# A change to a kernel

A Trainium2 kernel in raw Bass. Each change is traced through the code before it is run; then its result is given, and at the end why.

## The inputs

From the reference program:

~~~python
D_MODEL = 1024
BATCH = 1
SEQ = 1024
DEPTH = 1
DEC_BATCH = 8
DEC_SEQ = 8
PAST_LEN = 1024
PAGE_SIZE = 128
ATT_HEADS = 8
HEAD_DIM = 64
ATT_W = ATT_HEADS * HEAD_DIM
CONV_W = D_MODEL // 2
CONV_K = 3
POOL_WINDOWS = (2, 4, 8, 16)
POOL_GROUPS = len(POOL_WINDOWS)
POOL_GW = D_MODEL // 8
POOL_W = POOL_GROUPS * POOL_GW
POOL_STATE = max(POOL_WINDOWS) - 1
N_BRANCH = 3
FF = -(-8 * D_MODEL // (3 * 256)) * 256
Q_BLOCK = 128
ALPHA = (2 * DEPTH) ** 0.25
BETA = (8 * DEPTH) ** -0.25
LN_EPS = 1e-5
FORGET_BIAS = 3.0
OFF_Q = 0
OFF_K = OFF_Q + ATT_W
OFF_V = OFF_K + ATT_W
OFF_F = OFF_V + ATT_W
OFF_CB = OFF_F + ATT_HEADS
OFF_CC = OFF_CB + CONV_W
OFF_CH = OFF_CC + CONV_W
OFF_P = OFF_CH + CONV_W
OFF_G = OFF_P + POOL_W
IN_W = OFF_G + N_BRANCH * D_MODEL
kernel_name = "hybrid_conv_pool_forgetting_attn_decoder_step"
~~~

The reference program's inputs, by name, type and shape:

~~~text
x_prompt: float32 [1, 1024, 1024]
x_sample: float32 [8, 8, 1024]
cache_k: float32 [1, 80, 128, 8, 64]
cache_v: float32 [1, 80, 128, 8, 64]
cache_logf: float32 [1, 80, 128, 8]
state_conv: float32 [1, 8, 2, 512]
state_pool: float32 [1, 8, 15, 512]
page_table: int32 [8, 8]
c_prompt: float32 [1, 1024]
c_sample: float32 [8, 1024]
ada_w: float32 [1, 1024, 6144]
ada_b: float32 [1, 6144]
w_in: float32 [1, 1024, 6664]
b_forget: float32 [1, 8]
conv_w: float32 [1, 3, 512]
pool_w: float32 [1, 4, 128, 128]
pool_scale: float32 [1, 512]
w_br_attn: float32 [1, 512, 1024]
w_br_conv: float32 [1, 512, 1024]
w_br_pool: float32 [1, 512, 1024]
w_o: float32 [1, 1024, 1024]
ln1_g: float32 [1, 1024]
ln1_b: float32 [1, 1024]
w_gate_up: float32 [1, 1024, 5632]
w_down: float32 [1, 2816, 1024]
ln2_g: float32 [1, 1024]
ln2_b: float32 [1, 1024]
~~~

## The kernel

This version passes the check below. Parts that the changes do not touch are left out, as marked.

~~~python
from contextlib import ExitStack
import numpy as np
import concourse.bass as bass
from concourse import mybir
F32 = mybir.dt.float32
F32R = mybir.dt.float32r
I32 = mybir.dt.int32
ALU = mybir.AluOpType
ACT = mybir.ActivationFunctionType
P = 128
D = 1024
KD = D // P
NP = 1024
QT = NP // P
DB, DS = 8, 8
NS = DB * DS
T = 1092
TU = NP + NS
CH = T // 3
SC = NP - 2 * CH
H, HD = 8, 64
HP = H // 2
# ... lines 23 to 28 stand in the diff
PST = 15
LEAD = 16
FF = 2816
FFIT = FF // (2 * P)
OFF_Q, OFF_K, OFF_V, OFF_F = 0, HALF, 2 * HALF, 3 * HALF
OFF_CB = OFF_F + H
OFF_CC, OFF_CH, OFF_P, OFF_G = (OFF_CB + i * HALF for i in (1, 2, 3, 4))
ALPHA = 2 ** 0.25
EPS = 1e-5
NEG = -1.0e30
# ... lines 39 to 45 left out
NTILE = 2 * QT
# ... lines 47 to 51 left out
class Links:
# ... lines 53 to 58 left out
    def enter(self, turn, per):
        self.base, self.per, self.off, self.n = self.n, per, turn * per + self.n, 0
# ... lines 61 to 63 left out
def build(nc, a, out):
    with ExitStack() as ctx:
# ... lines 66 to 69 left out
        base = (nc.sbuf_base - size + 31) // 32 * 32
# ... lines 71 to 78 left out
        HSZ, MSZ = 4 * 2 * KD * T, 4 * KD * T
# ... lines 80 to 82 left out
        keep = Region(r_w, base + size - r_w)
        raw = [keep(f"raw{i}", [P, 8, P]) for i in range(RING)]
        whi = [keep(f"whi{i}", [P, 8, P], F32R) for i in range(RING)]
        wlo = [keep(f"wlo{i}", [P, 8, P], F32R) for i in range(RING)]
        ident = keep("ident", [P, P])
        identr = keep("identr", [P, P], F32R)
        maskr = keep("maskr", [P, P], F32R)
        mod = keep("mod", [P, 6 * KD, NCOND])
        vecs = keep("vecs", [P, NVEC])
        q_s = keep("q_s", [P, HP, NS])
        k_s = keep("k_s", [P, HP, NS])
        pst = keep("pst", [P, NT, DB * PST])
        cst = keep("cst", [P, NT, DB * 2])
        recip = keep("recip", [P, LEAD])
        zeros = keep("zeros", [P, 16])
        ones = keep("ones", [P, 1])
        eps = keep("eps", [P, 1])
# ... lines 100 to 111 stand in the diff
        merged = Region(r_m, MSZ)("merged", [P, KD, T])
        ahi = Region(r_a, MSZ // 2)("ahi", [P, NT, T], F32R)
        alo = Region(r_a + MSZ // 2, MSZ // 2)("alo", [P, NT, T], F32R)
        R = Region(r_h, HSZ)
        xtok = R("xtok", [P, QT + 1, D])
        c9 = R("c9", [NCOND, D])
        c9s = R("c9s", [NCOND, D])
        vtab = R("vtab", [NVEC, P])
# ... lines 120 to 126 stand in the diff
        ct = R("ct", [P, KD, 32])
        tail = 4 * NPG * DB * H
        S = Region(r_end - tail, tail)
        lfpast = S("lfpast", [P, NPG, DB, H])
        xt = Region(r_m, MSZ)("xt", [P, KD, T])
        R = Region(r_s + 4 * 2 * NP, r_end - tail - r_s - 4 * 2 * NP)
        S = Region(R.off, R.end - R.off)
        ht = [S("ht0", [P, T]), S("ht1", [P, T])]
        z8, nl8, e8 = R("z8", [H, T]), R("nl8", [H, T]), R("e8", [H, T])
        lfall = R("lfall", [NS, LK])
        dsamp = R("dsamp", [NS, LK])
        lfo = R("lfo", [P, QT, H])
        lfs = R("lfs", [NS, H])
        R = Region(r_m, MSZ)
        qhi, qlo = R("qhi", [P, T], F32R), R("qlo", [P, T], F32R)
        khi, klo = R("khi", [P, T], F32R), R("klo", [P, T], F32R)
        kv = R("kv", [P, T])
        vhi, vlo = R("vhi", [P, QT, P], F32R), R("vlo", [P, QT, P], F32R)
        S = Region(r_s, r_end - tail - r_s)
        decay = S("decay", [P, 2, NP])
        tok = R("tok", [P, QT + 1, P])
        pthi = [S(f"pthi{i}", [P, 4, 2, P], F32R) for i in range(2)]
        ptlo = [S(f"ptlo{i}", [P, 4, 2, P], F32R) for i in range(2)]
        prob = [S("prob0", [P, NP]), S("prob1", [P, NP])]
        R = Region(r_m, MSZ)
        kpage = R("kpage", [P, NPG, HALF])
# ... lines 153 to 162 stand in the diff
        S = Region(r_s, r_end - r_s)
        cc = S("cc", [P, T])
        u = S("u", [P, 2 + T])
        us = S("us", [P, DB, 2 + DS])
        yc = S("yc", [P, T])
        ulast = S("ulast", [P, 18])
        utok = S("utok", [18, P])
        S = Region(r_s, r_end - r_s)
        pb = S("pb", [P, LEAD + T])
        w1, w2 = S("w1", [P, LEAD + NP]), S("w2", [P, LEAD + NP])
        ps0, ps1, ps2 = (S(f"ps{i}", [P, DB, LEAD + DS]) for i in range(3))
        yp = S("yp", [P, T])
        ptok = S("ptok", [NS, 2, P])
        S = Region(r_s, r_end - r_s)
# ... lines 177 to 181 left out
        S = Region(r_s, r_end - r_s)
# ... lines 183 to 185 left out
        R = Region(r_h, HSZ)
# ... lines 187 to 192 left out
        psA, psB = pst_("psA", [P, 3, 512]), pst_("psB", [P, 3, 512])
# ... lines 194 to 199 left out
        def flat(ps):
            return ps[:, :, :].rearrange("p a b -> p (a b)")
# ... lines 202 to 205 left out
        nd_s = scratch("nd_s", [NS, LK])
# ... lines 207 to 238 left out
        def modrow_copy(act, j):
# ... lines 240 to 242 left out
            nc.scalar.copy(modrow[:, j % 2, :], mi[j % 2][:, 0:P]).then_inc(s["modrow_done"], 1)
        def mod_chunk(dve, j):
            dve.wait_ge(s["mod_tr"], j + 1)
            nc.vector.tensor_tensor(mod[:, 4 * j:4 * j + 4, :],
                                    mi[j % 2][:, P:2 * P].rearrange("p (a b) -> p a b", a=4)[:, :, 0:NCOND],
                                    vecs[:, V_ADA + 4 * j:V_ADA + 4 * j + 4, None].to_broadcast([P, 4, NCOND]),
                                    ALU.add).then_inc(s["mod_done"], 1)
        def apart(eng):
            eng.sem_inc(s["idle"], 1)
        def page_loads(eng, b, buf, name, loaded, pages=range(NPG)):
            for g in pages:
                page = eng.value_load(ptab[0:1, bass.ds(b * NPG + g, 1)], min_val=0, max_val=a[name].shape[1] - 1)
                eng.dma_start(buf[:, g, :], a[name][0, bass.ds(page, 1)].rearrange("o p h d -> p (o h d)")).then_inc(loaded, 16)
        def forget_loads(eng, b, loaded):
            for g in range(NPG):
                page = eng.value_load(ptab[0:1, bass.ds(b * NPG + g, 1)], min_val=0, max_val=a["cache_logf"].shape[1] - 1)
                eng.dma_start(lfpast[:, g, bass.ds(b, 1), :],
                              a["cache_logf"][0, bass.ds(page, 1), :, :].rearrange("o p h -> p o h")).then_inc(loaded, 16)
        block = ctx.enter_context(nc.Block())
        @block.sync
        def _(sp):
            def wunit(u, slot, src, shape=None):
# ... lines 265 to 271 left out
                sp.dma_start(dst, src).then_inc(raw_in[slot], 16)
# ... lines 273 to 284 left out
            for row, src in ((V_ADA, a["ada_b"].rearrange("o (t p) -> (o t) p", p=P)),
# ... lines 286 to 289 left out
                sp.dma_start(vtab[row:row + src.shape[0], :], src).then_inc(s["vec_in"], 16)
# ... lines 291 to 315 left out
            for b in range(DB):
                sp.dma_start(lfall[b * H:(b + 1) * H, PAST:LK], out["logf_sample"][0, b].rearrange("t h -> h t"),
# ... lines 318 to 321 left out
            sp.dma_start(nd_s, dsamp[:, :]).then_inc(s["nds_out"], 16)
            sp.dma_start(out["pool_sample"][0, :, 0:PST - DS, :], a["state_pool"][0, :, DS:PST, :]).then_inc(s["early_out"], 16)
            with sp.Fori(1, HP) as p:
                for j, off in enumerate((OFF_Q, OFF_K, OFF_V)):
                    wunit(p * 3 + (U_QKV + j), (U_QKV + j) % RING, tiles(w_in, p * P + off))
# ... lines 327 to 347 stand in the diff
            def branch_loads(u0, gate, w, first=0):
                with sp.Fori(first, 4) as i:
                    for j in range(2):
                        wunit(i * 3 + (u0 + j), (u0 + j) % RING, tiles(w_in, i * 256 + (OFF_G + gate * D + j * P)))
                    wunit(i * 3 + (u0 + 2), (u0 + 2) % RING, tiles(w, i * 256, 256), 4)
# ... lines 353 to 368 left out
            def dn_rows(u0, slot, i):
                rows = w_dn.rearrange("(i k p) n -> i p k n", k=2, p=P)
                for j in range(2):
                    src = rows[bass.ds(i, 1), :, :, j * 512:j * 512 + 512].rearrange("o p k n -> p (o k) n")
# ... lines 373 to 383 left out
            sp.dma_start(gb[:, 0, :], a["ln2_g"].to_broadcast([P, D])).then_inc(s["gb_in"], 16)
            sp.dma_start(gb[:, 1, :], a["ln2_b"].to_broadcast([P, D])).then_inc(s["gb_in"], 16)
# ... lines 386 to 396 left out
            sp.wait_ge(s["kst"], 32 * HP)
            sp.wait_ge(s["vst"], 32 * HP)
# ... lines 399 to 401 left out
        def _(pool):
            link = Links(pool, s["pool_link"])
            link(nc.gpsimd.memset(ident[:, :], 0.0))
            link(nc.gpsimd.affine_select(out=ident[:, :], in_=ident[:, :], compare_op=ALU.not_equal, fill=1.0,
                                         base=0, pattern=[[-1, P]], channel_multiplier=1))
            nc.gpsimd.tensor_copy(identr[:, :], ident[:, :]).then_inc(s["eye"], 1)
            link(nc.gpsimd.memset(fill[:, :], 0.0))
            link(nc.gpsimd.affine_select(out=fill[:, :], in_=fill[:, :], compare_op=ALU.is_ge, fill=NEG,
                                         base=0, pattern=[[-1, P]], channel_multiplier=1))
            nc.gpsimd.tensor_copy(maskr[:, :], fill[:, :]).then_inc(s["eye"], 1)
            nc.gpsimd.memset(zeros[:, :], 0.0).then_inc(s["consts"], 1)
            nc.gpsimd.memset(ones[:, :], 1.0).then_inc(s["consts"], 1)
            nc.gpsimd.memset(eps[:, :], EPS).then_inc(s["consts"], 1)
            def band(x, fill_, lo):
                return nc.gpsimd.affine_select(
                    out=x, in_=x, compare_op=ALU.is_ge, fill=fill_, base=0 if lo else DS - 1,
# ... lines 418 to 433 stand in the diff
                apart(pool)
                link(nc.gpsimd.tensor_copy(whi[slot][:, 0:n, :], raw[slot][:, 0:n, :]))
                nc.gpsimd.tensor_tensor(wlo[slot][:, 0:n, :], raw[slot][:, 0:n, :],
                                        whi[slot][:, 0:n, :].bitcast(F32), ALU.subtract).then_inc(s["w_split"], 1)
            def one(u, n=8):
                pool.wait_ge(raw_in[u % RING], 16 * (u // RING + 1))
# ... lines 440 to 442 left out
            def three(first, turns, extra=None, per=3):
                with pool.Fori(0, turns) as i:
                    link.enter(i, per)
# ... lines 446 to 475 left out
            pool.wait_ge(s["al_done"], NTILE * HP)
            pool.wait_ge(s["kst"], 32 * HP)
            pool.wait_ge(s["vst"], 32 * HP)
            nc.gpsimd.memset(qbd[:, :], 0.0).then_inc(s["qbd_zero"], 1)
# ... lines 480 to 482 left out
            def sample_values(b):
                page_loads(pool, b, vpage, "cache_v", s["vpg_in"])
                pool.dma_start(vpage[0:DS, NPG, :],
                               out["v_sample"][0, bass.ds(b, 1)].rearrange("o t h d -> t (o h d)")).then_inc(s["vnew_in"], 16)
            sample_values(0)
            with pool.Fori(1, DB) as b:
                pool.wait_ge(s["ov_done"], b)
# ... lines 490 to 497 left out
            for u_ in range(U_WO, U_FF):
                one(u_)
                k = u_ - U_WO - 3
                if 1 <= k <= 6:
# ... lines 502 to 504 left out
                    nc.gpsimd.tensor_tensor(ysum[:, :], merged[:, 0, :] if k == 1 else ysum[:, :], merged[:, k, :],
                                            ALU.add).then_inc(s["ysum_done"], 1)
            for k in range(KD):
                pool.wait_ge(s["hp_done"], KD + k + 1)
                pool.wait_ge(s["hs_done"], KD + k + 1)
                nc.gpsimd.tensor_scalar(merged[:, k, :], merged[:, k, :], aln[:, k:k + 1], aln[:, KD + k:KD + k + 1],
                                        ALU.mult, ALU.add).then_inc(s["xa_done"], 1)
# ... lines 512 to 515 left out
            for t in range(QT + 1):
# ... lines 517 to 519 left out
                nc.gpsimd.tensor_tensor(y, y, gb[0:n, 1, :], ALU.add).then_inc(s["yg_done"], 1)
        @block.scalar
        def _(act):
# ... lines 523 to 527 left out
            for g in range(1, 18, 2):
                act.wait_ge(s["x_tr"], g + 1)
                nc.scalar.copy(x_group(g), x_bank(g)).then_inc(s["x_act"], 1)
# ... lines 531 to 536 left out
            for k in range(KD):
# ... lines 538 to 543 left out
                nc.scalar.copy(hhi[:, k, :], ht[k % 2][:, :]).then_inc(s["hhi_done"], 1)
            act.wait_ge(s["lfp_tr"], 2)
            nc.scalar.copy(lfall[:, 0:PAST], flat(psB)[0:NS, 0:PAST]).then_inc(s["lfp_copied"], 1)
            act.wait_ge(s["z_done"], 1)
            link(nc.scalar.activation(e8[:, :], e8[:, :], ACT.Exp))
            nc.scalar.activation(e8[:, :], e8[:, :], ACT.Ln, bias=1.0).then_inc(s["e_done"], 1)
# ... lines 550 to 554 left out
            nc.scalar.copy(lfs[:, :], psB[0:NS, 2, P:P + H]).then_inc(s["lf_copied"], 1)
            act.wait_ge(s["lf_copied"], 1)
            act.dma_start(out["logf_sample"][0].rearrange("b t h -> (b t) h"), lfs[:, :]).then_inc(s["lfs_out"], 16)
            nc.scalar.copy(lfo[:, :, :], psB[:, 2, 0:QT * H].rearrange("p (a b) -> p a b", b=H)).then_inc(s["lf_copied"], 1)
            act.wait_ge(s["lf_copied"], 2)
            act.dma_start(out["logf_prompt"][0, 0].rearrange("(n p) h -> p n h", p=P), lfo[:, :, :]).then_inc(s["early_out"], 16)
            def token_major(p, ps, which, dram_p, dram_s, stored):
# ... lines 562 to 564 left out
                nc.scalar.copy(tok[0:NS, QT, :], ps[0:NS, 2, 0:P]).then_inc(s["tok_copied"], 1)
                act.wait_ge(s["tok_copied"], p * 2 + (which + 1))
                dp = out[dram_p][0, 0].rearrange("(n p) h d -> p n (h d)", p=P)
                act.dma_start(dp[:, :, bass.ds(p * P, P)], tok[:, 0:QT, :]).then_inc(s[stored], 16)
                ds_ = out[dram_s][0].rearrange("b t h d -> (b t) (h d)")
                act.dma_start(ds_[:, bass.ds(p * P, P)], tok[0:NS, QT, :]).then_inc(s[stored], 16)
            for first, last in ((0, 1), (1, HP)):
                with act.Fori(first, last) as p:
                    link.enter(p - first, 2)
                    act.wait_ge(s["q_done"], p + 1)
                    if first:
                        act.wait_ge(s["s_done"], p * NTILE)
                    else:
                        act.wait_ge(s["x_stored"], 16)
                    nc.scalar.activation(c3(qhi[:, :]), cols(psA), ACT.Copy, scale=HD ** -0.5).then_inc(s["qhi_done"], 1)
# ... lines 580 to 582 left out
                    if first:
                        act.wait_ge(s["mx_done"], p * NTILE)
                    else:
                        act.wait_ge(s["ndp_out"], 16)
                    for r in range(2):
                        act.dma_start(decay[:, r, :], nd_p[bass.ds(2 * p + r, 1), :].to_broadcast([P, NP])).then_inc(s["decay_in"], 16)
# ... lines 589 to 591 left out
                    nc.scalar.copy(c3(kv[:, :]), cols(psB)).then_inc(s["kv_done"], 1)
# ... lines 593 to 601 left out
                    nc.scalar.copy(c3(kv[:, :]), cols(psA)).then_inc(s["vf_done"], 1)
                    act.wait_ge(s["kst"], p * 32 + 32)
                    token_major(p, psA, 1, "v_prompt", "v_sample", "vst")
                    def exp(n):
                        w = (n // 2 + 1) * P
                        act.wait_ge(s["mx_done"], p * NTILE + (n + 1))
                        nc.scalar.activation(prob[n % 2][:, 0:w], prob[n % 2][:, 0:w], ACT.Exp, bias=negmax[:, n % 2:n % 2 + 1],
                                             accum_out=rowsum[:, n % 2:n % 2 + 1]).then_inc(s["p_done"], 1)
# ... lines 610 to 622 left out
                    def a_hi(i):
                        act.wait_ge(s["o_done"], p * QT + (i + 1))
                        for r in range(2):
                            rows = slice(HD * r, HD * r + HD)
                            nc.scalar.copy(ahi[rows, bass.ds(p, 1), i * P:(i + 1) * P],
                                           GP[i % 2][rows, 2:3, r * P:(r + 1) * P]).then_inc(s["ah_done"], 1)
# ... lines 629 to 640 left out
                link.leave(last - first)
            nc.scalar.copy(ahi[:, :, TU:T], zeros[:, :].rearrange("p (a b) -> p a b", a=NT)).then_inc(s["pad_done"], 1)
            def keys_t(b, g):
                act.wait_ge(s["kt_tr"], b * 2 * HP + (g + 1))
                nc.scalar.copy(kt_group(g), mi[0][:, :]).then_inc(s["kt_act"], 1)
            def sample(b, more):
# ... lines 647 to 659 stand in the diff
                nc.scalar.copy(ahi[:, :, bass.ds(b * DS + NP, DS)], att_s).then_inc(s["sah_done"], 1)
            for g in range(0, 2 * HP, 2):
                keys_t(0, g)
            with act.Fori(0, DB - 1) as b:
                sample(b, True)
            sample(DB - 1, False)
            def gates(j):
                with act.Fori(0, 4) as i:
                    for x, ps in (("A", psA), ("B", psB)):
# ... lines 669 to 674 left out
            with act.Fori(0, NT) as i:
                act.wait_ge(s["cc_done"], i + 1)
                nc.scalar.copy(c3(cc[:, :]), cols(psA)).then_inc(s["cc_copied"], 1)
                act.wait_ge(s["ul_tr"], i + 1)
                nc.scalar.copy(utok[:, :], mi[0][0:18, 0:P]).then_inc(s["ul_copied"], 1)
                act.wait_ge(s["ul_copied"], i + 1)
                act.dma_start(out["conv_prompt"][0, 0][:, bass.ds(i * P, P)], utok[0:2, :]).then_inc(s["ul_out"], 16)
                act.dma_start(out["conv_sample"][0].rearrange("b t c -> (b t) c")[:, bass.ds(i * P, P)], utok[2:18, :]).then_inc(s["ul_out"], 16)
                act.wait_ge(s["y_done"], i + 1)
                nc.scalar.copy(ahi[:, bass.ds(i, 1), :], yc[:, None, :]).then_inc(s["chi_done"], 1)
# ... lines 685 to 689 left out
            for g in range(NT):
# ... lines 691 to 694 left out
                nc.scalar.copy(c3(pb[:, LEAD:LEAD + T]), cols(GP[g % 2])).then_inc(s["pcopied"], 1)
# ... lines 696 to 699 left out
                nc.scalar.copy(ptok[:, 1, :], mi[0][0:NS, P:2 * P]).then_inc(s["pt2_copied"], 1)
                act.wait_ge(s["pt2_copied"], g + 1)
                act.dma_start(out["pool_prompt"][0, 0][:, g * P:(g + 1) * P], ptok[0:PST, 0, :]).then_inc(s["pt2_out"], 16)
                act.dma_start(out["pool_sample"][0, :, PST - DS:PST, g * P:(g + 1) * P], ptok[:, 1, :]).then_inc(s["pt2_out"], 16)
                act.wait_ge(s["pf_done"], g + 1)
                nc.scalar.copy(ahi[:, g, :], yp[:, :]).then_inc(s["phi_done"], 1)
# ... lines 706 to 713 left out
            for k in range(KD):
                act.wait_ge(s["mB" if k % 2 else "mA"], 8 + k // 2 + 1)
                nc.scalar.copy(hhi[:, k, :], merged[:, k, :]).then_inc(s["hhi_done"], 1)
# ... lines 717 to 728 left out
            act.wait_ge(s["consts"], 3)
            nc.scalar.activation(c3(rstd[:, :]), cols(psB), ACT.Sqrt, bias=eps[:, :]).then_inc(s["sd_done"], 1)
            for k in range(KD):
# ... lines 732 to 738 left out
                nc.scalar.copy(hhi[:, k, :], tmp[k % 2][:, :]).then_inc(s["hhi_done"], 1)
            def silu(i, k):
# ... lines 741 to 744 left out
                nc.scalar.activation(c3(sil[k][:, :]), cols(psA), ACT.Silu).then_inc(s["sil_done"], 1)
            def f_high(i, k):
# ... lines 747 to 750 left out
                nc.scalar.copy(ahi[:, k, :], ft[k][:, :]).then_inc(s["fhi_done"], 1)
# ... lines 752 to 767 left out
            for t in range(QT + 1):
                n = P if t < QT else NS
                act.wait_ge(s["yv_done"], t + 1)
                nc.scalar.activation(mv[0:n, t % 2, 2:3], mv[0:n, t % 2, 1:2], ACT.Sqrt, bias=eps[0:n, :]).then_inc(s["ysd_done"], 1)
                normal(t)
        @block.vector
        def _(dve):
            link = Links(dve, s["dve_link"])
            V = nc.vector
            def per_batch(m):
                return m[:, :, 1:NCOND, None].to_broadcast([P, m.shape[1], DB, DS])
            def modulate(k, x, y, shift, scale):
                new = y[:, NP:TU].rearrange("p (b t) -> p b t", b=DB)
                link(V.tensor_tensor(new, x[:, NP:TU].rearrange("p (b t) -> p b t", b=DB),
                                     mod[:, scale + k, 1:NCOND, None].to_broadcast([P, DB, DS]), ALU.mult))
                return V.tensor_tensor(new, new, mod[:, shift + k, 1:NCOND, None].to_broadcast([P, DB, DS]), ALU.add)
            dve.wait_ge(s["setup_tr"], 1)
            link(V.memset(ct[:, :, :], 0.0))
            V.tensor_copy(ct[:, :, 0:NCOND], mi[0][:, 0:KD * NCOND].rearrange("p (a b) -> p a b", a=KD)).then_inc(s["setup_copied"], 1)
            dve.wait_ge(s["setup_tr"], 2)
            link(V.tensor_copy(vecs[:, :], mi[1][:, 0:NVEC]))
            dve.wait_ge(s["setup_tr"], 3)
            V.tensor_copy(pst[:, :, :].rearrange("p a b -> p (a b)"), psA[:, 0, 0:NT * DB * PST]).then_inc(s["setup_copied"], 1)
            dve.wait_ge(s["setup_tr"], 4)
# ... lines 792 to 798 stand in the diff
            V.memset(xt[:, :, TU:T], 0.0).then_inc(s["x_dve"], 1)
            for j in range(4):
                mod_chunk(dve, j)
            dve.wait_ge(s["mod_done"], 4)
            V.tensor_scalar(mod[:, SC1:SC1 + KD, :], mod[:, SC1:SC1 + KD, :], 1.0, None, ALU.add).then_inc(s["sc1_done"], 1)
# ... lines 804 to 823 left out
            V.scalar_tensor_tensor(out=e8[:, :], in0=z8[:, :], scalar=-1.0, in1=z8[:, :], op0=ALU.mult, op1=ALU.min).then_inc(s["z_done"], 1)
# ... lines 825 to 828 left out
            dve.wait_ge(s["consts"], 2)
            V.tensor_tensor_scan(z8[:, 0:NP], ones[0:H, 0:1].to_broadcast([H, NP]), nl8[:, 0:NP], 0.0,
                                 ALU.mult, ALU.subtract).then_inc(s["scan_done"], 1)
            mod_chunk(dve, 4)
            mod_chunk(dve, 5)
            for first, last in ((0, 1), (1, HP)):
                with dve.Fori(first, last) as p:
                    link.enter(p - first, 3 + 2 * NTILE)
                    dve.wait_ge(s["qhi_done"], p + 1)
                    if first:
                        dve.wait_ge(s["s_done"], p * NTILE)
                    link(V.scalar_tensor_tensor(out=c3(qlo[:, :]), in0=cols(psA), scalar=HD ** -0.5,
                                                in1=c3(qhi[:, :].bitcast(F32)), op0=ALU.mult, op1=ALU.subtract))
                    V.tensor_scalar(q_s[:, bass.ds(p, 1), :], psA[:, 2:3, SC:SC + NS], HD ** -0.5, None, ALU.mult).then_inc(s["ql_done"], 1)
# ... lines 843 to 848 left out
                    V.tensor_copy(k_s[:, bass.ds(p, 1), :], kv[:, None, NP:TU]).then_inc(s["kl_done"], 1)
                    if not first:
                        dve.wait_ge(s["lfnew_in"], 16 * DB)
                        dve.wait_ge(s["lfp_copied"], 1)
                        V.tensor_tensor_scan(dsamp[:, :], ones[0:NS, 0:1].to_broadcast([NS, LK]), lfall[:, :], 0.0,
                                             ALU.mult, ALU.subtract).then_inc(s["scan_done"], 1)
# ... lines 855 to 860 left out
                    def scores_max(n):
                        r, i = n % 2, n // 2
                        w = (i + 1) * P
                        dve.wait_ge(s["s_done"], p * NTILE + (n + 1))
# ... lines 865 to 871 left out
                        V.tensor_scalar(negmax[:, n % 2:n % 2 + 1], rowmax[:, n % 2:n % 2 + 1], -1.0, None,
                                        ALU.mult).then_inc(s["mx_done"], 1)
                    def normalise(n):
                        w = (n // 2 + 1) * P
                        dve.wait_ge(s["p_done"], p * NTILE + (n + 1))
                        link(V.reciprocal(rowinv[:, n % 2:n % 2 + 1], rowsum[:, n % 2:n % 2 + 1]))
                        V.tensor_scalar(prob[n % 2][:, 0:w], prob[n % 2][:, 0:w], rowinv[:, n % 2:n % 2 + 1], None,
                                        ALU.mult).then_inc(s["pn_done"], 1)
# ... lines 880 to 887 left out
                    def a_low(i):
                        for r in range(2):
                            rows = slice(HD * r, HD * r + HD)
                            dve.wait_ge(s["ah_done"], p * NTILE + (2 * i + r + 1))
# ... lines 892 to 913 left out
            link(V.tensor_tensor(scaled[:, :, :], sc2, b1, ALU.mult))
            link(V.tensor_tensor(sh2, sh2, scaled[:, :, :], ALU.add))
            link(V.tensor_tensor(sc2, sc2, g1, ALU.mult))
            link(V.tensor_scalar(aln[:, :], vecs[:, V_L1G:V_L1G + 2 * KD], ALPHA, None, ALU.mult))
            V.tensor_copy(alo[:, :, TU:T], zeros[:, :].rearrange("p (a b) -> p a b", a=NT)).then_inc(s["pad_done"], 1)
            dve.wait_ge(s["qbd_zero"], 1)
            dve.wait_ge(s["kst"], 32 * HP)
            dve.wait_ge(s["vst"], 32 * HP)
            def queries(b):
                for r in range(2):
                    rows = slice(HD * r, HD * r + HD)
                    V.tensor_copy(qbd[rows, :].rearrange("p (a c) -> p a c", c=80)[:, :, r * DS:(r + 1) * DS],
                                  q_s[rows, :, bass.ds(b * DS, DS)]).then_inc(s["qbd_done"], 1)
                V.tensor_copy(kt_s[:, :, PAST:LK], k_s[:, :, bass.ds(b * DS, DS)]).then_inc(s["qbd_done"], 1)
            def keys_t(b, g):
# ... lines 929 to 955 stand in the diff
                V.tensor_tensor(alo[:, :, bass.ds(b * DS + NP, DS)], att_s,
                                ahi[:, :, bass.ds(b * DS + NP, DS)].bitcast(F32), ALU.subtract).then_inc(s["sal_done"], 1)
            queries(0)
# ... lines 959 to 965 stand in the diff
            def branch(j):
                if j == 1:
                    dve.wait_ge(s["ul_out"], 32 * NT)
                if j == 2:
                    dve.wait_ge(s["pt2_out"], 32 * NT)
                with dve.Fori(0, 4) as i:
                    link.enter(i, 2 if j else 0)
                    for k, x in enumerate("AB"):
                        dve.wait_ge(s[f"b{x}"], i + (4 * j + 1))
                        to = merged[:, bass.ds(2 * i + k, 1), :].rearrange("p o (c n) -> p (o c) n", c=3)
                        g3 = c3(sg[k][:, :])
                        if j == 0:
                            V.tensor_tensor(to, cols(GP[k]), g3, ALU.mult).then_inc(s[f"m{x}"], 1)
                        else:
                            link(V.tensor_tensor(c3(part[k][:, :]), cols(GP[k]), g3, ALU.mult))
                            whole = merged[:, bass.ds(2 * i + k, 1), :]
                            V.tensor_tensor(whole, whole, part[k][:, None, :], ALU.add).then_inc(s[f"m{x}"], 1)
# ... lines 983 to 988 left out
            with dve.Fori(0, NT) as i:
# ... lines 990 to 994 left out
                V.tensor_tensor(c3(u[:, 2:2 + T]), cols(psB), c3(cc[:, :]), ALU.mult).then_inc(s["u_done"], 1)
# ... lines 996 to 1009 left out
                V.tensor_tensor(c3(yc[:, :]), cols(psA), c3(yc[:, :]), ALU.mult).then_inc(s["y_done"], 1)
# ... lines 1011 to 1022 left out
            dve.wait_ge(s["consts"], 4 + LEAD)
# ... lines 1024 to 1047 left out
            for g in range(NT):
                dve.wait_ge(s["mhi_done"], g + 1)
                V.scalar_tensor_tensor(out=c3(alo[:, g, :]), in0=cols(GP[g % 2]), scalar=vecs[:, V_PS + g:V_PS + g + 1],
                                       in1=c3(ahi[:, g, :].bitcast(F32)), op0=ALU.mult, op1=ALU.subtract).then_inc(s["mlo_done"], 1)
# ... lines 1052 to 1057 left out
            for k in range(KD):
# ... lines 1059 to 1065 left out
                V.scalar_tensor_tensor(out=merged[:, k, :], in0=x[:, :], scalar=ALPHA, in1=t[:, :], op0=ALU.mult,
                                       op1=ALU.add).then_inc(s["wo_ev"], 1)
# ... lines 1068 to 1145 left out
        def _(pe):
            mm, tr = nc.tensor.matmul, nc.tensor.transpose
# ... lines 1148 to 1230 left out
            for first, last in ((0, 1), (1, HP)):
                with pe.Fori(first, last) as p:
# ... lines 1233 to 1255 left out
                    def token_major(ps, which):
# ... lines 1257 to 1259 left out
                        tr(ps[0:NS, 2, 0:P], kv[:, NP:TU], ident[:, :]).then_inc(s["tok_tr"], 1)
# ... lines 1261 to 1272 left out
                    def scores(n):
                        r, i = n % 2, n // 2
                        rows = slice(HD * r, HD * r + HD)
# ... lines 1276 to 1279 left out
                        else:
                            pe.wait_ge(s["mx_done"], p * NTILE + (n - 1))
# ... lines 1282 to 1290 left out
                        m.then_inc(s["s_done"], 1)
                    def transposes(n):
                        pe.wait_ge(s["pn_done"], p * NTILE + (n + 1))
# ... lines 1294 to 1301 left out
                    def values(i):
                        o = GP[i % 2][:, 2, 0:2 * P]
                        if i >= 2:
                            pe.wait_ge(s["al_done"], p * NTILE + 2 * (i - 1))
# ... lines 1306 to 1320 left out
                    for i in range(QT):
                        for n in (2 * i, 2 * i + 1):
                            transposes(n)
                            if n + 2 < NTILE:
                                scores(n + 2)
                        values(i)
            pe.wait_ge(s["al_done"], NTILE * HP)
            def keys_t(b, groups):
                for g in groups:
                    if g % HP == 0:
                        pe.wait_ge(s["kpg_in"], b * (16 * NPG) + 16 * NPG)
                    if g >= 2:
                        pe.wait_ge(s["kt_dve" if g % 2 else "kt_act"], b * HP + g // 2)
                    for j in range(4):
                        m = tr(mi[g % 2][:, j * P:(j + 1) * P], kpage[:, 4 * (g // HP) + j, (g % HP) * P:(g % HP + 1) * P], ident[:, :])
                    m.then_inc(s["kt_tr"], 1)
            def sample(b, more):
# ... lines 1338 to 1365 stand in the diff
                for k in range(HP):
                    m = mm(att_s[:, k, :], om[:, k * P:(k + 1) * P], fold[:, :], start=True, stop=True)
                m.then_inc(s["fold_done"], 1)
            keys_t(0, range(2 * HP))
            with pe.Fori(0, DB - 1) as b:
# ... lines 1371 to 1389 left out
            with pe.Fori(0, NT) as i:
# ... lines 1391 to 1397 left out
                tr(mi[0][0:18, 0:P], ulast[:, :], ident[:, :]).then_inc(s["ul_tr"], 1)
                pe.wait_ge(s["y_done"], i + 1)
            branch(1, U_BRC, (s["y_done"], NT), (s["u_done"], NT), ((s["clo_done"], NT),))
            for g in range(NT):
# ... lines 1402 to 1411 left out
                tr(mi[0][0:NS, P:2 * P], pb[:, LEAD + NP:LEAD + TU], ident[:, :]).then_inc(s["pt2_tr"], 1)
# ... lines 1413 to 1444 left out
            def downs(i, u0, slot):
                for h in range(2):
                    unit(u0 + h)
                    for t in range(4 * h, 4 * h + 4):
                        if t < 2:
                            pe.wait_ge(s["sil_done" if t == 0 else "ft_done"], 2 * i + 3 if not (isinstance(i, int) and i == FFIT - 1) else 2 * FFIT)
# ... lines 1451 to 1496 left out
~~~

## The check

Each version is built for the chip and then run in the instruction-level simulator with its race detector on. The run must end, and the outputs must be finite and agree with the reference within bounds. A version can fail by a data race, a semaphore race, a deadlock, NaN or inf, wrong values, a read of memory that it has not written, or a refusal by the build. The simulator fills memory that was never written with NaN and refuses most reads of bytes that still belong to an earlier tile.

## Change 1, to the kernel above

~~~diff
--- before.py
+++ after.py
@@ -23,6 +23,8 @@
 PAST, PAGE = 1024, 128
 NPG = PAST // PAGE
 LK = PAST + DS
+KH = PAST // 2
+LR = KH + DS
 HALF = 512
 NT = HALF // P
 POOL_WIN = (2, 4, 8, 16)
@@ -100,12 +102,13 @@
         scaled = keep("scaled", [P, KD, NCOND])
         aln = keep("aln", [P, 2 * KD])
         stat = keep("stat", [P, 16])
+        other = keep("other", [P, 1])
         rowmax, negmax, rowsum, rowinv = (stat[:, 2 * i:2 * i + 2] for i in range(4))
         bfor = keep("bfor", [H, 1])
         ptab = keep("ptab", [1, DB * NPG], I32)
-        maskn = keep("maskn", [NS, DS])
-        fold = keep("fold", [NS, DS])
-        blockmask = keep("blockmask", [NS, H])
+        maskn = keep("maskn", [P, DS])
+        fold = keep("fold", [P, DS])
+        blockmask = keep("blockmask", [P, H])
         r_s, r_end = keep.off, base + size
         hhi = Region(r_h, HSZ)("hhi", [P, KD, T], F32R)
         hlo = Region(r_h + HSZ // 2, HSZ // 2)("hlo", [P, KD, T], F32R)
@@ -120,7 +123,7 @@
         stok = R("stok", [DB * PST, HALF])
         ctok = R("ctok", [DB * 2, HALF])
         fill = R("fill", [P, P])
-        foldh, maskh = R("foldh", [NS, H, DS]), R("maskh", [NS, H, DS])
+        foldh, maskh = R("foldh", [P, H, DS]), R("maskh", [P, H, DS])
         R = Region(r_a, MSZ)
         ada = [R("ada0", [P, KD, 512]), R("ada1", [P, KD, 512])]
         modrow = R("modrow", [P, 2, P])
@@ -153,10 +156,10 @@
         kt_s = R("kt_s", [P, HP, LK])
         S = Region(r_s, r_end - r_s)
         vpage = S("vpage", [P, NPG + 1, HALF])
-        decs = S("decs", [NS, LK])
-        ptrs = S("ptrs", [P, NPG + 1, NS])
+        decs = S("decs", [P, LR])
+        ptrs = S("ptrs", [P, NPG // 2 + 1, P])
         qbd = S("qbd", [P, 320])
-        om = S("om", [NS, HALF])
+        om = S("om", [P, HALF])
         S = Region(r_s, r_end - r_s)
         sg = [S("sg0", [P, T]), S("sg1", [P, T])]
         part = [S("part0", [P, T]), S("part1", [P, T])]
@@ -327,21 +330,26 @@
             for j in range(2):
                 wunit(U_BRA + j, (U_BRA + j) % RING, tiles(w_in, OFF_G + j * P))
             wunit(U_BRA + 2, (U_BRA + 2) % RING, tiles(a["w_br_attn"][0], 0, 2 * P), 4)
+            sp.wait_ge(s["s_done"], NTILE * HP)
+            for half in range(2):
+                page_loads(sp, 0, kpage, "cache_k", s["kpg_in"], range(4 * half, 4 * half + 4))
             sp.wait_ge(s["al_done"], NTILE * HP)
             sp.wait_ge(s["vl_done"], HP)
             sp.wait_ge(s["vst"], 32 * HP)
             sp.wait_ge(s["kst"], 32 * HP)
             sp.wait_ge(s["o_done"], QT * HP)
             def sample_loads(b):
-                for half in range(2):
-                    if not isinstance(b, int):
-                        sp.wait_ge(s["kt_tr"], b * 2 * HP - HP * (1 - half))
-                        apart(sp)
+                for half in range(0 if isinstance(b, int) else 2):
+                    sp.wait_ge(s["kt_tr"], b * 2 * HP - HP * (1 - half))
+                    apart(sp)
                     page_loads(sp, b, kpage, "cache_k", s["kpg_in"], range(4 * half, 4 * half + 4))
                 if not isinstance(b, int):
                     sp.wait_ge(s["pt_tr"], 2 * b)
                     apart(sp)
-                sp.dma_start(decs[:, :], nd_s[bass.ds(b * H, H), None, :].to_broadcast([H, DS, LK])).then_inc(s["dec_in"], 16)
+                for half in range(2):
+                    for c, src, w in ((0, half * KH, KH), (KH, PAST, DS)):
+                        sp.dma_start(decs[half * NS:(half + 1) * NS, c:c + w],
+                                     nd_s[bass.ds(b * H, H), None, src:src + w].to_broadcast([H, DS, w])).then_inc(s["dec_in"], 16)
             sample_loads(0)
             with sp.Fori(1, DB) as b:
                 sample_loads(b)
@@ -418,16 +426,20 @@
                     pattern=[[-DS if lo else DS, H]] + ([[0, DS]] if len(x.shape) == 3 else []),
                     channel_multiplier=1 if lo else -1)
             link(nc.gpsimd.memset(blockmask[:, :], 1.0))
-            link(band(blockmask[:, :], 0.0, True))
-            link(band(blockmask[:, :], 0.0, False))
             link(nc.gpsimd.memset(foldh[:, :, :], 0.0))
-            link(nc.gpsimd.affine_select(out=foldh[:, :, :], in_=foldh[:, :, :], compare_op=ALU.not_equal, fill=1.0,
-                                         base=0, pattern=[[-DS, H], [-1, DS]], channel_multiplier=1))
             link(nc.gpsimd.memset(maskh[:, :, :], NEG))
-            link(band(maskh[:, :, :], 0.0, True))
-            link(band(maskh[:, :, :], 0.0, False))
-            nc.gpsimd.affine_select(out=maskh[:, :, :], in_=maskh[:, :, :], compare_op=ALU.is_gt, fill=0.0,
+            for half in range(2):
+                rows = slice(NS * half, NS * half + NS)
+                link(band(blockmask[rows, :], 0.0, True))
+                link(band(blockmask[rows, :], 0.0, False))
+                link(nc.gpsimd.affine_select(out=foldh[rows, :, :], in_=foldh[rows, :, :], compare_op=ALU.not_equal, fill=1.0,
+                                             base=0, pattern=[[-DS, H], [-1, DS]], channel_multiplier=1))
+            rows = slice(NS, 2 * NS)
+            link(band(maskh[rows, :, :], 0.0, True))
+            link(band(maskh[rows, :, :], 0.0, False))
+            nc.gpsimd.affine_select(out=maskh[rows, :, :], in_=maskh[rows, :, :], compare_op=ALU.is_gt, fill=0.0,
                                     base=0, pattern=[[DS, H], [1, DS]], channel_multiplier=-1).then_inc(s["consts"], 1)
+            pool.wait_ge(s["consts"], 4)
             for t in range(LEAD):
                 nc.gpsimd.memset(recip[:, t:t + 1], 1.0 / (t + 1)).then_inc(s["consts"], 1)
             def parts(slot, n=8):
@@ -647,13 +659,13 @@
                 if more:
                     keys_t(b + 1, 0)
                 act.wait_ge(s["sm_done"], b + 1)
-                nc.scalar.activation(decs[:, :], decs[:, :], ACT.Exp, bias=negmax[0:NS, 0:1],
-                                     accum_out=rowsum[0:NS, 0:1]).then_inc(s["se_done"], 1)
+                nc.scalar.activation(decs[:, :], decs[:, :], ACT.Exp, bias=negmax[:, 0:1],
+                                     accum_out=rowsum[:, 0:1]).then_inc(s["se_done"], 1)
                 if more:
                     keys_t(b + 1, 2)
                     keys_t(b + 1, 4)
                 act.wait_ge(s["pt_tr"], b * 2 + 1)
-                nc.scalar.copy(ptrs[:, 0:NPG, :].rearrange("p a b -> p (a b)"), psB[:, 0, :]).then_inc(s["pt_act"], 1)
+                nc.scalar.copy(ptrs[:, 0:NPG // 2, :].rearrange("p a b -> p (a b)"), psB[:, 0, :]).then_inc(s["pt_act"], 1)
                 if more:
                     keys_t(b + 1, 6)
                 act.wait_ge(s["fold_done"], b + 1)
@@ -792,7 +804,7 @@
             V.tensor_copy(cst[:, :, :].rearrange("p a b -> p (a b)"), psA[:, 1, 0:NT * DB * 2]).then_inc(s["setup_copied"], 1)
             dve.wait_ge(s["consts"], 4)
             link(V.tensor_reduce(fold[:, :], foldh[:, :, :].rearrange("p h t -> p t h"), mybir.AxisListType.X, ALU.add))
-            link(V.tensor_reduce(maskn[:, :], maskh[:, :, :].rearrange("p h t -> p t h"), mybir.AxisListType.X, ALU.add))
+            link(V.tensor_reduce(maskn[:, :], maskh[:, :, :].rearrange("p h t -> p t h"), mybir.AxisListType.X, ALU.min))
             for g in range(0, 18, 2):
                 dve.wait_ge(s["x_tr"], g + 1)
                 V.tensor_copy(x_group(g), x_bank(g)).then_inc(s["x_dve"], 1)
@@ -929,27 +941,33 @@
                 dve.wait_ge(s["kt_tr"], b * 2 * HP + (g + 1))
                 V.tensor_copy(kt_group(g), mi[1][:, :]).then_inc(s["kt_dve"], 1)
             def sample(b, more):
-                dve.wait_ge(s["dec_in"], b * 16 + 16)
-                link(V.tensor_tensor(decs[:, PAST:LK], decs[:, PAST:LK], maskn[:, :], ALU.add))
+                dve.wait_ge(s["dec_in"], b * 64 + 64)
+                link(V.tensor_tensor(decs[:, KH:LR], decs[:, KH:LR], maskn[:, :], ALU.add))
                 dve.wait_ge(s["ss_done"], b + 1)
                 apart(dve)
-                link(V.tensor_tensor_reduce(decs[:, :], flat(psA)[0:NS, 0:LK], decs[:, :], 1.0, NEG, ALU.add, ALU.max,
-                                            rowmax[0:NS, 0:1]))
-                V.tensor_scalar(negmax[0:NS, 0:1], rowmax[0:NS, 0:1], -1.0, None, ALU.mult).then_inc(s["sm_done"], 1)
+                link(V.tensor_tensor_reduce(decs[:, :], flat(psA)[:, 0:LR], decs[:, :], 1.0, NEG, ALU.add, ALU.max,
+                                            rowmax[:, 0:1]))
+                link(V.tensor_scalar(other[0:NS, :], rowmax[NS:2 * NS, 0:1], -1.0, None, ALU.mult))
+                link(V.tensor_scalar(other[NS:2 * NS, :], rowmax[0:NS, 0:1], -1.0, None, ALU.mult))
+                V.scalar_tensor_tensor(out=negmax[:, 0:1], in0=rowmax[:, 0:1], scalar=-1.0, in1=other[:, :], op0=ALU.mult,
+                                       op1=ALU.min).then_inc(s["sm_done"], 1)
                 if more:
                     queries(b + 1)
                     keys_t(b + 1, 1)
                     keys_t(b + 1, 3)
                 dve.wait_ge(s["se_done"], b + 1)
-                link(V.reciprocal(rowinv[0:NS, 0:1], rowsum[0:NS, 0:1]))
-                V.tensor_scalar(decs[:, :], decs[:, :], rowinv[0:NS, 0:1], None, ALU.mult).then_inc(s["sp_done"], 1)
+                link(V.tensor_copy(other[0:NS, :], rowsum[NS:2 * NS, 0:1]))
+                link(V.tensor_copy(other[NS:2 * NS, :], rowsum[0:NS, 0:1]))
+                link(V.tensor_tensor(other[:, :], other[:, :], rowsum[:, 0:1], ALU.add))
+                link(V.reciprocal(rowinv[:, 0:1], other[:, :]))
+                V.tensor_scalar(decs[:, :], decs[:, :], rowinv[:, 0:1], None, ALU.mult).then_inc(s["sp_done"], 1)
                 dve.wait_ge(s["pt_tr"], b * 2 + 2)
-                V.tensor_copy(ptrs[0:DS, NPG, :], psB[0:DS, 1, 0:NS]).then_inc(s["pt_dve"], 1)
+                V.tensor_copy(ptrs[0:DS, NPG // 2, :], psB[0:DS, 1, 0:P]).then_inc(s["pt_dve"], 1)
                 if more:
                     keys_t(b + 1, 5)
                 dve.wait_ge(s["ov_done"], b + 1)
-                V.tensor_tensor(om[:, :].rearrange("p (h d) -> p h d", h=H), psB[0:NS, 2, :].rearrange("p (h d) -> p h d", h=H),
-                                blockmask[:, :, None].to_broadcast([NS, H, HD]), ALU.mult).then_inc(s["om_done"], 1)
+                V.tensor_tensor(om[:, :].rearrange("p (h d) -> p h d", h=H), psB[:, 2, :].rearrange("p (h d) -> p h d", h=H),
+                                blockmask[:, :, None].to_broadcast([P, H, HD]), ALU.mult).then_inc(s["om_done"], 1)
                 if more:
                     keys_t(b + 1, 7)
                 dve.wait_ge(s["sah_done"], b + 1)
@@ -959,7 +977,7 @@
             for g in range(1, 2 * HP, 2):
                 keys_t(0, g)
             with dve.Fori(0, DB - 1) as b:
-                link.enter(b, 3)
+                link.enter(b, 8)
                 sample(b, True)
             link.leave(DB - 1)
             sample(DB - 1, False)
@@ -1338,28 +1356,33 @@
                 pe.wait_ge(s["qbd_done"], b * 3 + 3)
                 pe.wait_ge(s["kt_act"], b * HP + HP)
                 pe.wait_ge(s["kt_dve"], b * HP + HP)
-                for c, w in ((0, 512), (512, 512), (1024, DS)):
+                for bank, w in ((0, KH), (1, DS)):
                     for k in range(HP):
-                        m = mm(psA[0:NS, c // 512, 0:w], qbd[:, k * NS:(k + 1) * NS], kt_s[:, k, c:c + w],
-                               start=k == 0, stop=k == HP - 1)
+                        for half in range(2):
+                            c = PAST if bank else half * KH
+                            m = mm(psA[half * NS:(half + 1) * NS, bank, 0:w], qbd[:, k * NS:(k + 1) * NS], kt_s[:, k, c:c + w],
+                                   start=k == 0, stop=k == HP - 1)
                 m.then_inc(s["ss_done"], 1)
                 if more:
                     keys_t(b + 1, range(5))
                 pe.wait_ge(s["sp_done"], b + 1)
                 apart(pe)
-                for g in range(NPG):
-                    m = tr(psB[:, 0, g * NS:(g + 1) * NS], decs[:, g * P:(g + 1) * P], ident[0:NS, 0:NS])
+                for g in range(NPG // 2):
+                    m = tr(psB[:, 0, g * P:(g + 1) * P], decs[:, g * P:(g + 1) * P], ident[:, :])
                 m.then_inc(s["pt_tr"], 1)
-                tr(psB[0:DS, 1, 0:NS], decs[:, PAST:LK], ident[0:NS, 0:NS]).then_inc(s["pt_tr"], 1)
+                tr(psB[0:DS, 1, 0:P], decs[:, KH:LR], ident[:, :]).then_inc(s["pt_tr"], 1)
                 if more:
                     keys_t(b + 1, [5])
                 pe.wait_ge(s["vpg_in"], b * (16 * NPG) + 16 * NPG)
                 pe.wait_ge(s["vnew_in"], b * 16 + 16)
                 pe.wait_ge(s["pt_act"], b + 1)
                 pe.wait_ge(s["pt_dve"], b + 1)
-                for g in range(NPG):
-                    mm(psB[0:NS, 2, :], ptrs[:, g, :], vpage[:, g, :], start=g == 0, stop=False)
-                mm(psB[0:NS, 2, :], ptrs[0:DS, NPG, :], vpage[0:DS, NPG, :], start=False, stop=True).then_inc(s["ov_done"], 1)
+                hpg = NPG // 2
+                for g in range(hpg):
+                    for half in range(2):
+                        rows = slice(half * NS, (half + 1) * NS)
+                        mm(psB[rows, 2, :], ptrs[:, g, rows], vpage[:, half * hpg + g, :], start=g == 0, stop=half == 0 and g == hpg - 1)
+                mm(psB[rows, 2, :], ptrs[0:DS, hpg, rows], vpage[0:DS, NPG, :], start=False, stop=True).then_inc(s["ov_done"], 1)
                 if more:
                     keys_t(b + 1, [6, 7])
                 pe.wait_ge(s["om_done"], b + 1)
~~~

### Trace

1. The hunks, in order.
- Constants `KH`=512, `LR`=520.
- `other` [P,1] is added to `keep`; `maskn`, `fold` and `blockmask` go from 64 to 128 partitions.
- `foldh` and `maskh` go to 128 partitions.
- `decs` becomes [128,520], `ptrs` [128,5,128], `om` [128,512].
- SP: the batch-0 `kpage` loads move up behind `s_done`; `decs` is filled by four DMAs on `dec_in`.
- Pool: the masks are built per half, and a wait on `consts` is added.
- ACT: Exp on 128 rows, and a copy of four `ptrs` slots.
- DVE: the mask reduction uses `min`; softmax statistics are exchanged between halves through `other`; `link.enter(b, 8)`.
- PE: scores use psA banks 0 and 1, with half 1 on partitions 64-127; transposes are 128 wide; values go to psB bank 2 in two halves.

2. Space and aliasing. Behind `vpage` (9·512·4 = 18432 bytes), `decs` shrinks 4128→2080, `ptrs` grows 2304→2560, and `qbd` and `om` keep 1280 and 2048. That phase shrinks. `other` moves `r_s` by a small amount. `size` and several other phases are left out, so the total cannot be formed. The wider tables keep their bytes per partition. `decs`, `ptrs`, `qbd` and `om` now lie at about 18432..26400 from `r_s`, over `ptlo` and the start of `prob0`. SP waits for `al_done`, `o_done`, `kst` and `vst` before the first `decs` load. Pool waits for `al_done` before the `qbd` memset, and DVE and ACT write after PE's sample work, which follows `pe.wait_ge(s["al_done"], NTILE * HP)`. Closed.

3. Does the early `kpage` load overwrite live data? `kpage` covers 0..16384 of `r_m`. At 4384 bytes each, `qhi`, `qlo`, `khi` and `klo` reach 17536, and `kv`, `vhi`, `vlo` and `tok` lie beyond. So only the four score operands are overwritten. The new wait is `sp.wait_ge(s["s_done"], NTILE * HP)` = 64, which is the last score of p=3; PE matmuls complete in program order by the Trainium skill's TensorE page. The splits that read `qhi` and `khi` produce those operands, so they come earlier. `kt_s`, which overlaps `kv` and `tok`, is still written only behind an `al_done` wait: PE's for the transposed keys, and Pool's, through `qbd_zero`, for `queries(0)`; `al_done` does not cover the stores that read `tok`, but the part of `kt_s` over `tok` is written by DVE, behind its own waits for `kst` and `vst`. Nothing SP issues between the new wait and the old ones feeds the prompt attention, so no cycle appears. `kpg_in` still gets 128 per batch; `range(0 if isinstance(b, int) else 2)` prevents a second batch-0 load.

4. `decs` loads. Half 0 takes columns 0..511 and then 1024..1031; half 1 takes 512..1023 and then 1024..1031. Destinations are disjoint and cover all 128×520 elements. Each batch adds 4·16 = 64; DVE waits for 64 at b=0, 256 at b=3, 512 at b=7. Can batch b+1 fill the count early? SP first waits for `pt_tr` 2·b, which means that both transposes of the previous batch have finished reading `decs`. No.

5. Masks on Pool. `blockmask`, `foldh` and `maskh` are set whole by linked memsets, so rows 64-127 are written before use. With the slice at 64, the patterns are right if the channel index counts from the operand's first partition; the Trainium skill does not say for this instruction, and the code depends on that. Under that count, half 1 of `fold` is 1 where row mod 8 = t, and `blockmask` marks head row//8. `maskh` rows 0-63 stay NEG, so half 0 loses the eight new keys; rows 64-127 hold NEG only for t > row mod 8 in the row's own head. Does the reduction preserve that? `ALU.min` over h gives NEG if any head does, else 0; half 0 gives NEG rather than 8·NEG. Good.

6. The `consts` count. `zeros`, `ones`, `eps` and the final mask give 4. `pool.wait_ge(s["consts"], 4)` is met by Pool's already issued instructions, and only afterwards do the 16 `recip` increments start. DVE's wait for 4 therefore cannot be met by a `recip` memset. The later wait for `4 + LEAD` = 20 still matches.

7. Scores. For bank 0, k=0..3, half 0 writes rows 0-63 from keys 0..511 and half 1 writes rows 64-127 from 512..1023. Bank 1 gets both halves' eight new-key columns. Two groups are open in one bank: does half 1's `start` clear half 0's bits? The Trainium skill's PSUM page gives the zero region as bank × quadrants written, and says that groups in different quadrants are independent. Rows 0-63 are quadrants 0-1 and rows 64-127 are 2-3. Closed. `flat(psA)[:, 0:LR]` is then bank 0 and bank 1 columns 0..7, all written.

8. DVE statistics. `other[0:NS]` takes minus `rowmax[64:128]`, and the reverse; each has one SBUF input, starting at quadrant 2 or 0, and an output starting at 0 or 2. `scalar_tensor_tensor` then reads `rowmax` and `other`, both from partition 0, which is the same-quadrant start the skill's VectorE page asks for. min(-own, -other) is minus the joint maximum. After `se_done` the sums are swapped, added and inverted. Is `other` overwritten while the unlinked `negmax` instruction reads it? That instruction raises `sm_done`, ACT's Exp waits for it, and DVE waits for `se_done`. No. ACT's next `rowsum` write waits for the next `sm_done`, after the linked read.

9. Link count per trip: mask add 1, reduce 2, two negations 4, two copies 6, add 7, reciprocal 8. `queries`, `keys_t`, the `om` product and the `alo` subtraction have none. This agrees with `link.enter(b, 8)`.

10. Exp: half 0's masked columns are near -1e30 and give 0; finite biases leave no inf. The two halves' sums are added once, so the denominator counts 1024 past keys plus the allowed new ones.

11. Transposes. g=0..3 fill psB bank 0 columns 0..511 with [key, half·64+row]. The tail gives [8,128] in bank 1. ACT copies 4·128 = 512 columns into slots 0-3, DVE copies 0:128 into slot 4, and PE waits for `pt_act` and `pt_dve`. Where `att_s` lies is left out. If it shares a psB bank, the fold comes after those waits and `om_done`, and the next transposes need the next `sp_done`, behind this batch's `att_s` readers. Closed for psB.

12. Values. Half 0 uses pages g, half 1 uses 4+g, with `ptrs[:, g, rows]` choosing matching columns. After the loops `rows` is still 64:128, so the new-value matmul adds `vpage[0:DS, NPG, :]` to half 1 only. Half 0 stops at g=3, half 1 at the tail matmul. Each half starts once on its own quadrants. `om` covers 128 written rows; the fold contracts all 128 partitions, adding the halves.

13. Weighing. Counts, ranges and bit regions all close. The remaining doubts are the channel origin of the sliced `affine_select` and the unseen total space. The riskiest new access is the early `kpage` load, which is closed by the `s_done` wait and the 16384 < 17536 boundary. The forecast is a pass.

Verdict before the run: it passes the check (chance of passing: 82 in 100).

### Result

The version passed the check.

## Why change 1 passed

A near version failed with a data race:

~~~text
RaceCondition: Serialization hazard (Pool instruction with Q7 core 0 writing SBUF partitions 64-79 then Pool instruction with Q7 core 4 writing SBUF partitions 64-79): the earlier instruction is Pool instruction #26 and engine Pool is only synchronized with Pool instructions through #25 when the current instruction issues; two Q7 cores both reading, or both writing, the same 16 SBUF partitions at the same time can corrupt data and hang the Pool engine (seen on trn2 hardware). Make the Pool engine wait for the earlier instruction's completion before it issues the current one.
Earlier instruction:
[cut]
~~~

From that version to this one:

~~~diff
--- before.py
+++ after.py
@@ -440,4 +440,5 @@
             nc.gpsimd.affine_select(out=maskh[rows, :, :], in_=maskh[rows, :, :], compare_op=ALU.is_gt, fill=0.0,
                                     base=0, pattern=[[DS, H], [1, DS]], channel_multiplier=-1).then_inc(s["consts"], 1)
+            pool.wait_ge(s["consts"], 4)
             for t in range(LEAD):
                 nc.gpsimd.memset(recip[:, t:t + 1], 1.0 / (t + 1)).then_inc(s["consts"], 1)
~~~

The riskiest place is the change of start partition on Pool. The last mask instruction, on `maskh[rows, :, :]` with `rows = slice(NS, 2 * NS)`, starts at partition 64, so Q7 core 0 serves partitions 64-79. The next instruction, `nc.gpsimd.memset(recip[:, t:t + 1], ...)`, starts at 0, so core 4 serves those partitions. The tensors differ; the shared 16 partitions are the hazard.

The line that orders them is `pool.wait_ge(s["consts"], 4)`. `zeros`, `ones`, `eps` and the last `affine_select` give 1+1+1+1 = 4, so the wait passes only when that select has completed. The near version lacks exactly this line, and its message names core 0 then core 4 on partitions 64-79. Its printed part names no operands, but the one added line stands between that select and the first `recip` memset, and the select is the only Pool instruction starting at partition 64 before that line that is not wrapped in `link(...)`; so the pair is the select (#26) and the first `recip` memset.

The deciding rule, two cores writing one group of 16 partitions, comes from the message, which gives it as seen on trn2 hardware. The Trainium skill's GPSIMD page adds that consecutive Pool instructions are no barrier between cores. The earlier band and fold selects are each wrapped in `link(...)`; its body is left out. In the kernel before the change these tables had 64 rows from partition 0, so core k kept the same partitions throughout. This version on a chip: not run.

The trace in hindsight. The forecast was right, but the trace did not close the deciding risk. Step 6 counted 4 correctly and read the added wait only as keeping DVE's wait from being met by a `recip` increment; it never followed the start change from 64 to 0 across the Q7 cores. Step 13 named the early `kpage` load as the riskiest access instead.

One reason in step 2 is false, though its conclusion holds: DVE does not write this space only after PE's sample work. `queries(0)` writes `qbd` after `qbd_zero`, and the mask add writes `decs` after `dec_in`, both ahead of DVE's wait for the scores; Pool and SP raise those only after their own waits for `al_done`.

The pass settles, for the simulator, step 5's doubt about the channel origin of the sliced select and step 2's unformed space total. Step 11's place of `att_s` and step 2's `size` rested on left-out lines; step 5 rested on a conditional guess.

To carry over. When a change splits a Pool instruction into partition slices, map the Q7 cores from each operand's start partition and check for a completion wait wherever the start changes between consecutive Pool instructions, including the first unsliced one after, even when the tensors differ.
